# A change to a kernel

A Trainium2 kernel in raw Bass. Each change is traced through the code before it is run; then its result is given, and at the end why.

## The inputs

From the reference program:

~~~python
D_MODEL = 1024
BATCH = 1
SEQ = 1024
DEPTH = 1
DEC_BATCH = 8
DEC_SEQ = 1
PAST_LEN = 8192
PAGE_SIZE = 128
POOL_WIDTH = D_MODEL // 2
POOL_WINDOWS = (2, 4, 8, 16)
N_POOL_GROUPS = len(POOL_WINDOWS)
POOL_GROUP_DIM = POOL_WIDTH // N_POOL_GROUPS
POOL_STATE_LEN = max(POOL_WINDOWS) - 1
N_HEADS = 8
QK_NOPE_DIM = 64
QK_ROPE_DIM = 32
QK_HEAD_DIM = QK_NOPE_DIM + QK_ROPE_DIM
V_HEAD_DIM = 64
MLA_WIDTH = N_HEADS * V_HEAD_DIM
Q_LORA_RANK = 384
KV_LORA_RANK = 256
MIX_WIDTH = POOL_WIDTH + MLA_WIDTH
IN_WIDTH = POOL_WIDTH + Q_LORA_RANK + KV_LORA_RANK + QK_ROPE_DIM
D_FF = 2816
CONV_WIDTH = 3
CONV_STATE_LEN = CONV_WIDTH - 1
ROPE_BASE = 10000.0
RMS_EPS = 1e-6
Q_BLOCK = 128
kernel_name = "hymba_pool_mla_convffn_step"
~~~

The reference program's inputs, by name, type and shape:

~~~text
x_prompt: float32 [1, 1024, 1024]
x_sample: float32 [8, 1, 1024]
cache_ckv: float32 [1, 640, 128, 256]
cache_kpe: float32 [1, 640, 128, 32]
state_pool: float32 [1, 8, 15, 512]
state_conv: float32 [1, 8, 2, 2816]
page_table: int32 [8, 64]
g_mix: float32 [1, 1024]
w_in: float32 [1, 1024, 1184]
g_q_a: float32 [1, 384]
w_uq: float32 [1, 384, 768]
g_qn: float32 [1, 80]
g_kv_a: float32 [1, 256]
w_uk: float32 [1, 256, 8, 64]
g_kn: float32 [1, 80]
w_uv: float32 [1, 256, 8, 64]
w_pool: float32 [1, 4, 128, 128]
s_pool: float32 [1, 512]
g_out: float32 [1, 1024]
w_o: float32 [1, 1024, 1024]
g_ffn: float32 [1, 1024]
w_gate: float32 [1, 1024, 2816]
w_up: float32 [1, 1024, 2816]
conv_w: float32 [1, 3, 2816]
conv_b: float32 [1, 2816]
w_down: float32 [1, 2816, 1024]
~~~

## The kernel

This version passes the check below. Parts that the changes do not touch are left out, as marked.

~~~python
from contextlib import ExitStack
import math
import numpy as np
import concourse.bass as bass
from concourse import mybir
F32 = mybir.dt.float32
F32R = mybir.dt.float32r
I32 = mybir.dt.int32
ALU = mybir.AluOpType
ACT = mybir.ActivationFunctionType
AX = mybir.AxisListType
P = 128
D = 1024
DC = D // P
SEQ = 1024
NB = 8
PAST = 8192
# ... lines 18 to 20 left out
PT = NT - 1
PW = D // 2
WINDOWS = (2, 4, 8, 16)
HIST = max(WINDOWS) - 1
NH, DN, DR, DV = 8, 64, 32, 64
DH = DN + DR
HR = DR // 2
# ... lines 28 to 33 left out
EPS = 1e-6
SCALE = DH ** -0.5
ROPE_BASE = 10000.0
# ... lines 37 to 39 left out
def row_broadcast(ap, n):
    return bass.AP(ap.tensor, ap.offset, [[0, P], [1, n]])
# ... lines 42 to 55 left out
    def sb(self, name, shape, dt=F32, side="left"):
        return self.stack.enter_context(self.nc.sbuf_tensor(f"{self.tag}_{name}", shape, dt, side=side))
    def at(self, name, shape, dt, offset):
        return self.nc.alloc_sbuf_tensor_at(f"{self.tag}_{name}", shape, dt, offset=offset)
    def ps(self, name, shape, dt=F32):
        return self.stack.enter_context(self.nc.psum_tensor(f"{self.tag}_{name}", shape, dt))
    def sem(self, name):
        return SEMAPHORES.alloc(self.nc, f"{self.tag}_{name}")
POST = [(0, 1, 0) for _ in range(NT)]
class Steps:
    def __init__(self, eng, sem, base=None):
        self.eng, self.sem, self.n, self.base = eng, sem, 0, base
    def __call__(self, ins):
        self.n += 1
        ins.then_inc(self.sem, 1)
        self.wait(self.n)
    def mark(self, ins):
        self.n += 1
        ins.then_inc(self.sem, 1)
        return self.n
    def wait(self, n):
        self.eng.wait_ge(self.sem, n if self.base is None else self.base + n)
def newton_rsqrt(dve, step, out, mean, guess, tmp):
    step(dve.tensor_tensor(tmp, guess, guess, ALU.mult))
    step(dve.tensor_tensor(tmp, tmp, mean, ALU.mult))
    step(dve.tensor_scalar(tmp, tmp, -0.5, 1.5, ALU.mult, ALU.add))
    return dve.tensor_tensor(out, tmp, guess, ALU.mult)
# ... lines 83 to 104 left out
        rot = c.sb("rot", [P, 4, HR])
# ... lines 106 to 118 left out
        mean = keep.room[:, 5 * D + PW:6 * D].rearrange("p (g t) -> p g t", g=4)
# ... lines 120 to 124 left out
        keep.counts = c.at("counts", [P, 4, 16], F32, free_raw + 4480)
        averaged, counts_in = keep.averaged, keep.counts_in = c.sem("averaged"), c.sem("counts_in")
# ... lines 127 to 135 left out
        act_step, dve_step, pool_step = c.sem("act_step"), c.sem("dve_step"), c.sem("pool_step")
# ... lines 137 to 148 left out
        keep.projected, keep.u_out, keep.kpe_out, keep.state_kept = projected, u_out, kpe_out, state_kept
        keep.u_kept, keep.q_kept, keep.kv_kept, keep.w_kv_in = u_kept, q_kept, kv_kept, w_kv_in
        keep.q_turned, keep.kv_turned, keep.stored_kv = q_turned, kv_turned, stored_kv
        keep.roped, keep.w_lo_done, keep.pages_in = roped, w_lo_done, pages_in
# ... lines 153 to 514 left out
        self.nc, self.io, self.keep, self.T, self.out = nc, io, keep, tr, out
        self.w_uq = c.at("w_uq", [P, RQ // P, NH * DH], F32, keep.base)
        at, piece = keep.heads_at, 4 * DH
# ... lines 518 to 537 left out
        at = keep.spare_at
        lat_hi1 = c.at("lat_hi1", [P, 5, P], F32R, at)
        at += 4 * 5 * P
        self.ss = place("ss", [P, 2, NH])
        self.mean, self.log, self.guess, self.rs = (place(n, [P, 2 * NH]) for n in ("mean", "log", "guess", "rs"))
# ... lines 543 to 554 left out
        self.rot = spare[:, q_size:q_size + 4 * NH * HR].rearrange("p (n h d) -> p n h d", n=4, h=NH)
# ... lines 556 to 560 left out
        self.squared, self.summed, self.guessed = c.sem("squared"), c.sem("summed"), c.sem("guessed")
        self.q_scaled, self.k_ready, self.rotated = c.sem("q_scaled"), c.sem("k_ready"), c.sem("rotated")
        self.act_step, self.dve_step, self.pool_step = c.sem("act_step"), c.sem("dve_step"), c.sem("pool_step")
        self.gains = c.sem("gains")
        self.averaged, self.sample_d = keep.averaged, c.sem("sample_d")
        self.NCONST = 8
        keep.mask_in = c.sem("mask_in")
# ... lines 568 to 581 left out
        nc, io, keep, consts = self.nc, self.io, self.keep, self.consts
# ... lines 583 to 594 left out
        nc, keep, w_uk, w_uq = self.nc, self.keep, self.keep.w_uk, self.w_uq
# ... lines 596 to 638 left out
        nc, keep, T, number, units = self.nc, self.keep, self.T, self.number, self.units
# ... lines 640 to 691 left out
        nc, keep, G = self.nc, self.keep, 4 * DH
# ... lines 693 to 703 left out
        for sem in (self.keep.q_kept, self.keep.kv_kept):
# ... lines 705 to 711 left out
        nc, keep, T, number = self.nc, self.keep, self.T, self.number
        sq_q, sq_k, sq_e, kpe_ss, s_pool = self.sq_q, self.sq_k, self.sq_e, self.kpe_ss, self.s_pool
        step = Steps(act, self.act_step)
# ... lines 715 to 801 left out
        nc, keep = self.nc, self.keep
        sq_q, sq_k, kpe_ss, ss, mean, log, guess, rs = (self.sq_q, self.sq_k, self.kpe_ss, self.ss, self.mean, self.log,
                                                        self.guess, self.rs)
        g_row, q_nat, k_nat, s_sum = self.g_row, self.q_nat, self.k_nat, self.s_sum
        step = Steps(dve, self.dve_step)
# ... lines 807 to 882 left out
        nc, keep, q_nat, rot = self.nc, self.keep, self.q_nat, self.rot
        step = Steps(pool, self.pool_step)
# ... lines 885 to 899 left out
def attend_prompt(nc, io, keep):
    with ExitStack() as stack:
# ... lines 902 to 906 left out
        total = c.sb("total", [P, 2])
        inv = c.sb("inv", [P, 2])
        S = c.ps("S", [P, 2, SEQ])
        T = c.ps("T", [P, 2, 512])
        O = c.ps("O", [P, 2, 512])
        scored, masked, maxed, exped, normed = (c.sem(n) for n in ("scored", "masked", "maxed", "exped", "normed"))
# ... lines 913 to 916 left out
            c.sem("mirror_step"), c.sem("norm_guessed"), c.sem("arm_made"), c.sem("arm_guessed"), c.sem("mirror_made"))
# ... lines 918 to 927 stand in the diff
# ... lines 928 to 930 left out
        for n, (hp, i, e) in enumerate(items):
# ... lines 932 to 942 left out
        def _(sp):
            sp.dma_start(keep.mixed_dram[:, 0:4, :], keep.mixT[:, 0:4, :]).then_inc(keep.mixed_stored, 16)
            for hp in range(NH // 2):
                sp.wait_ge(out_kept, PT * (hp + 1))
                sp.dma_start(keep.mixed_dram[:, 4 + hp, 0:SEQ], keep.mixT[:, 4 + hp, 0:SEQ]).then_inc(keep.mixed_stored, 16)
        @block.gpsimd
        def _(pool):
            step = Steps(pool, mirror_step)
            first = keep.v_row[:, :, 0]
            gather(nc, io, keep, 0, (0,))
# ... lines 953 to 962 stand in the diff
            nc.gpsimd.tensor_tensor(keep.s_new[0:NB], mine, off, ALU.add)
            pool.wait_ge(norm_guessed, 1)
            step(newton_rsqrt(nc.gpsimd, step, stat[STEP], stat[SQUARE], stat[GUESS], stat[LOG]))
# ... lines 966 to 989 left out
            for ck in range(2):
                nc.gpsimd.tensor_tensor(keep.fresh[:, 0, ck, :].rearrange("p (h d) -> p h d", h=NH),
                                        keep.w_mirror.rearrange("p (h d) -> p h d", h=NH),
                                        keep.u[:, ck, 0, :].unsqueeze(2).to_broadcast([P, NH, DN]), ALU.mult)\
                  .then_inc(made_step, 1)
                pool.wait_ge(made_step, ck + 1)
                nc.gpsimd.tensor_tensor(keep.fresh[:, 0, ck, :], keep.fresh[:, 0, ck, :], keep.w_uk[:, ck, :], ALU.add)\
                  .then_inc(w_made, 1)
            for ck in range(2):
                pool.wait_ge(w_hi_set, ck + 1)
# ... lines 1000 to 1005 stand in the diff
# ... lines 1006 to 1014 left out
            def prepare(u):
# ... lines 1016 to 1018 left out
                if what == "w":
                    for j in range(4):
                        h, ck = divmod(4 * k + j, 2)
                        last = nc.tensor.transpose(t[0:DN, j * P:(j + 1) * P], keep.w_uk[:, ck, h * DN:(h + 1) * DN],
# ... lines 1023 to 1033 stand in the diff
                        for h in range(NH):
                            last = nc.tensor.matmul(t[:, (ck * NH + h) * NB:(ck * NH + h + 1) * NB], w_ukT[ck][:, h, :],
                                                    mirrorT[:, h, :], start=True, stop=True)
# ... lines 1037 to 1117 left out
        def _(act):
# ... lines 1119 to 1148 left out
            def keep_prepared(u):
# ... lines 1150 to 1152 left out
                if what == "w":
                    for ck in range(2):
# ... lines 1155 to 1165 stand in the diff
                last.then_inc(kept, 1)
            def split_w(ck):
                act.wait_ge(w_made, ck + 1)
                nc.scalar.activation(keep.w_hi[:, 0, ck, :], keep.fresh[:, 0, ck, :], ACT.Copy).then_inc(w_hi_set, 1)
# ... lines 1170 to 1186 left out
CHUNK = P * 8
CHUNKS = PAST // CHUNK
TILES = PAST // P
PAIRS = TILES // 2
WIDE = NH * DN
RING = CHUNKS * 3 // 2
RAWS = (TILES + 1) * NH
CELLS = RAWS + 2 * TILES * NH + TILES
EXTRA = 2 * D - CELLS
XS = 3
HALF_AT = tuple(n for n in range(19, PAIRS) if n != 28)
# ... lines 1198 to 1209 stand in the diff
            nc.gpsimd.indirect_dma_start(dst, None, rows, at).then_inc(keep.slot_in[s], 16)
def cache_and_merge(nc, io, keep):
    START, PACE = 36, 7
    with ExitStack() as stack:
        c = Ctx(nc, stack, "ca")
        slot_in = keep.slot_in
        lat, kpe = keep.lat, keep.kpe_ring
# ... lines 1217 to 1235 left out
        small = split + 8 * D
# ... lines 1237 to 1239 left out
        top_of = [small + 4 * EXTRA]
        def after(name, shape):
            n = 4 * int(np.prod(shape[1:]))
            top_of.append(top_of[-1] + (n + 31) // 32 * 32)
            return c.at(name, shape, F32, top_of[-2])
        cells = after("cells", [P, 2, CELLS])
# ... lines 1246 to 1256 stand in the diff
        peak = after("peak", [NH, 1])
# ... lines 1258 to 1268 stand in the diff
        eps, mix_mean, mix_log, mix_guess, r_mix, x_mean, x_log, x_guess, r_x1, ssx = (
# ... lines 1270 to 1275 left out
        TT, KP, CT = banks[:, 4:6, :], banks[:, 6, :], banks[:, 7, :]
        topT, spread = CT[0:NH, RK:RK + P], CT[:, RK + P:RK + P + NH]
        OUT, T = KS, TT
# ... lines 1279 to 1289 stand in the diff
        totalled = c.sem("totalled")
        top_turned, peaked, diag_set, top_spread = (c.sem("top_turned"), c.sem("peaked"), c.sem("diag_set"),
                                                    c.sem("top_spread"))
        complete, pool_step = c.sem("complete"), c.sem("pool_step")
        act_step, pe_summed = c.sem("act_step"), c.sem("pe_summed")
        kpe_squared = keep.kpe_squared = c.sem("kpe_squared")
        w_in, w_made, w_hi_set, w_step = (c.sem(n) for n in ("w_in", "w_made", "w_hi_set", "w_step"))
# ... lines 1297 to 1320 left out
        keep.half_done, keep.h_lo_done, keep.x1_half, keep.x1_stored = half_done, h_lo_done, x1_half, stored
        keep.tiles_stored = [16 * len(range(n, NT, XS)) for n in range(XS)]
# ... lines 1323 to 1326 left out
        def _(sp):
            def load_m(i):
# ... lines 1329 to 1342 stand in the diff
            for j in range(2 * DC):
                k, g = divmod(j, 2)
                if j >= 2:
                    sp.wait_ge(w_o_lo_done, j - 1)
# ... lines 1347 to 1352 stand in the diff
            for i in range(1, XS):
# ... lines 1354 to 1356 left out
            sp.wait_ge(complete, NB)
# ... lines 1358 to 1380 left out
        PARTS = ((0, TILES * 3 // 4), (TILES * 3 // 4, TILES))
        def sequences(eng, body, last=None):
            for b in range(NB):
                body(b % 2, b, b // 2)
        @block.gpsimd
        def _(pool):
            def chunk_sums(i):
                n = width(i)
                pool.wait_ge(mix_squared, i + 1)
# ... lines 1390 to 1437 stand in the diff
        @block.tensor
        def _(pe):
            def chunk_in(par, r, n):
                pe.wait_ge(slot_in[par * CHUNKS + n], r * 32 + 32)
# ... lines 1442 to 1461 left out
            def keys(par, b, n):
                pe.wait_ge(lo_done, b * PAIRS + n + 1)
                for t in range(2):
                    if n >= 1 or b > 0:
                        pe.wait_ge(scored, b * TILES + 2 * n + t - 1)
                    terms = [(x, w, ck) for ck in range(2) for x, w in ((hi, w_hi), (hi, w_lo), (lo, w_hi))]
                    for m, (x, w, ck) in enumerate(terms):
# ... lines 1469 to 1487 stand in the diff
                    pe.wait_ge(ctx_out, b)
                for t in range(TILES + 1):
                    q = t % 4
                    v = lat[par][t // 8][:, (t % 8) * RK:(t % 8 + 1) * RK] if t < TILES else keep.ckv_s[:]
                    last = nc.tensor.matmul(CT[q * 32:q * 32 + NH, 0:RK], probs[:, t, :], v, start=(t < 4),
                                            stop=(t >= TILES - 3))
                last.then_inc(weighted, 1)
            def sequence(par, b, r):
                first, final = (b == n for n in (0, NB - 1))
# ... lines 1497 to 1506 stand in the diff
                        spread_top(b - 1)
                    if n == 18 and not first:
                        weigh(1 - par, b - 1)
                    if n + 1 < PAIRS:
                        turn(par, b, r, n + 1)
# ... lines 1512 to 1526 stand in the diff
            def project(i, a):
# ... lines 1528 to 1612 left out
        def _(act):
            def sequence(par, b, r):
                later = b > 0
                for n in range(PAIRS):
                    act.wait_ge(turned, b * PAIRS + n + 1)
                    if n >= 2 or later:
                        act.wait_ge(keyed, b * TILES + 2 * n - 2)
                    nc.scalar.activation(hi[:, n % 2], TT[:, n % 2, :].rearrange("p (t c k) -> p t c k", t=2, c=2),
                                         ACT.Copy).then_inc(hi_done, 1)
                    if n == 3 and later:
                        guess_norms(b - 1)
                    if n == 27 and b == NB - 1:
                        guess_norms(b, 0, *PARTS[0])
                    if n == 16 and later:
                        exp(1 - par, b - 1)
                    if n >= 1:
                        squares(par, b, n - 1)
# ... lines 1630 to 1636 stand in the diff
                        if n in HALF_AT:
                            split_w_o(HALF_AT.index(n))
                        if n == 25:
                            square_mixed(0)
                        if n == 26:
                            split_mixed(0)
# ... lines 1643 to 1676 left out
            def hidden_hi(i):
# ... lines 1678 to 1680 left out
                if i == PT:
                    act.wait_ge(h_turned, 2 * i + 1)
                    nc.scalar.activation(keep.h_hi[:, :, SEQ:TOK], T[:, 0, 0:DC * NB].rearrange("p (c t) -> p c t", t=NB),
                                         ACT.Copy).then_inc(h_hi_done, 1)
                    return
                for u in range(2):
                    act.wait_ge(h_turned, 2 * i + u + 1)
# ... lines 1688 to 1698 stand in the diff
                  .then_inc(kpe_squared, 1)
            def squares(par, b, n):
                for t in range(2):
                    act.wait_ge(keyed, b * TILES + 2 * n + t + 1)
                    if n >= 1 or b > 0:
                        act.wait_ge(summed, b * TILES + 2 * n + t - 1)
                    nc.scalar.activation(SQ[:, t, :], KK[:, t, :], ACT.Square).then_inc(squared, 1)
            def split_w(b, ck):
                act.wait_ge(w_made, 2 * (b - 1) + ck + 1)
# ... lines 1708 to 1714 stand in the diff
                act.wait_ge(shifted, b + 1)
                if b > 0:
                    act.wait_ge(weighted, b)
                nc.scalar.activation(probs[:], raw[:, par], ACT.Exp).then_inc(probs_done, 1)
# ... lines 1719 to 1748 left out
        def _(dve):
# ... lines 1750 to 1758 left out
            def refresh_sum(b, ck):
                dve.wait_ge(w_step, 2 * (b - 1) + ck + 1)
                nc.vector.tensor_tensor(fresh[:, b % 2, ck, :], fresh[:, b % 2, ck, :], keep.w_uk[:, ck, :], ALU.add)\
                  .then_inc(w_made, 1)
            def refresh_lo(b, ck):
                dve.wait_ge(w_hi_set, 2 * (b - 1) + ck + 1)
# ... lines 1765 to 1777 stand in the diff
                    dve.wait_ge(hi_done, b * PAIRS + n + 1)
                    if n >= 2 or later:
                        dve.wait_ge(keyed, b * TILES + 2 * n - 2)
                    nc.vector.tensor_tensor(lo[:, n % 2], TT[:, n % 2, :].rearrange("p (t c k) -> p t c k", t=2, c=2),
                                            hi[:, n % 2].bitcast(F32), ALU.subtract).then_inc(lo_done, 1)
                    if n == 0 and later:
                        sums(1 - par, b - 1, PAIRS - 1)
                    if n in FRESH_AT and b < NB - 1:
# ... lines 1786 to 1799 stand in the diff
                        if n in HALF_AT:
                            split_w_o(HALF_AT.index(n))
                        if n == 28:
                            split_mixed(0)
# ... lines 1804 to 1870 left out
            def sums(par, b, n, tiles=(0, 1)):
                for t in tiles:
                    dve.wait_ge(squared, b * TILES + 2 * n + t + 1)
                    nc.vector.tensor_tensor(raw[:, par, 2 * n + t, :], KK[:, t, :].rearrange("p (h d) -> p h d", d=DN)[:, :, 0],
# ... lines 1875 to 1885 stand in the diff
            def tail(par, b, n):
                if n == TOP_AT:
                    dve.wait_ge(complete, b + 1)
                    nc.vector.tensor_reduce(top[:], raw[:, par].rearrange("p t h -> p h t"), AX.X, ALU.max)\
                      .then_inc(maxed, 1)
                elif n == PEAK_AT:
                    dve.wait_ge(top_turned, b + 1)
                    nc.vector.tensor_reduce(peak[:], topT, AX.X, ALU.max).then_inc(peaked, 1)
                    dve.wait_ge(peaked, b + 1)
                    nc.vector.tensor_scalar(diag[:], keep.ident[0:NH, 0:NH], peak[:], None, ALU.mult)\
                      .then_inc(diag_set, 1)
                elif n == SPREAD_AT:
                    dve.wait_ge(top_spread, b + 1)
                    nc.vector.tensor_copy(top_all[:], spread).then_inc(reduced, 1)
                elif n == TOTAL_AT:
                    dve.wait_ge(probs_done, b + 1)
                    nc.vector.tensor_reduce(keep.total[:, bass.ds(b, 1), :].rearrange("p o h -> p (o h)"),
                                            probs[:].rearrange("p t h -> p h t"), AX.X, ALU.add)\
                      .then_inc(totalled, 1)
                elif n == CTX_AT:
                    dve.wait_ge(weighted, b + 1)
# ... lines 1907 to 1918 stand in the diff
            nc.vector.memset(eps[:], EPS).then_inc(eps_set, 1)
# ... lines 1920 to 1954 left out
        self.nc, self.io, self.keep = nc, io, keep
        at, newc_size = keep.after_uv, (4 * FC * (2 + NB) + 31) // 32 * 32
        self.free = at + newc_size + 4 * FC * TOK
        keep.newc = c.at("newc", [P, FC, 2 + NB], F32, at)
        keep.gT = c.at("gT", [P, FC, TOK], F32, at + newc_size)
# ... lines 1960 to 1970 left out
        self.raw = (keep.gate_raw, up_raw[:])
        self.w_hi, self.w_lo = (gate_hi[:], up_hi[:]), (gate_lo[:], up_lo[:])
        self.gate, self.acc, self.sig = room[:, 0, :], room[:, 1, 0:TOK], room[:, 2, 0:TOK]
        self.rows = keep.gT[0:20, FC - 3:FC, :].rearrange("p c t -> p (c t)")[:, 0:FF]
# ... lines 1975 to 1985 left out
        keep.down_in = [c.sem(f"down_in{n}") for n in range(2)]
        keep.mlp = self
# ... lines 1988 to 1996 left out
        io, keep, rows = self.io, self.keep, self.rows
# ... lines 1998 to 2001 left out
        for par in range(2):
# ... lines 2003 to 2009 left out
        nc, keep, GU = self.nc, self.keep, (self.G, self.U)
        def product(kind, js):
            for k in range(DC):
                for n, (w, h) in enumerate(((self.w_hi, keep.h_hi), (self.w_hi, keep.h_lo), (self.w_lo, keep.h_hi))):
                    for j in js:
                        ins = nc.tensor.matmul(GU[kind][:, j, :], w[kind][:, k, :], h[:, k, j * F3:(j + 1) * F3],
                                               start=(k == 0 and n == 0), stop=(k == DC - 1 and n == 2))
            return ins
# ... lines 2018 to 2043 left out
        nc, keep = self.nc, self.keep
# ... lines 2045 to 2047 left out
        for sem, n in zip(keep.x1_stored, keep.tiles_stored):
# ... lines 2049 to 2070 left out
        nc, keep = self.nc, self.keep
# ... lines 2072 to 2075 left out
        for sem, n in zip(keep.x1_stored, keep.tiles_stored):
# ... lines 2077 to 2127 left out
    RING = 6
# ... lines 2129 to 2131 left out
        self.nc, self.io, self.keep = nc, io, keep
# ... lines 2133 to 2137 left out
        self.raw = [keep.down_raw[:, 0, :], keep.down_raw[:, 1, :]] + [more[:, n, :] for n in range(self.RING - 2)]
# ... lines 2139 to 2169 left out
        RING = self.RING
# ... lines 2171 to 2180 left out
        io, keep, y, y_s, RUNS = self.io, self.keep, self.y, self.y_s, self.RUNS
# ... lines 2182 to 2217 left out
        nc, keep, mlp, RUNS, GROUP = self.nc, self.keep, self.keep.mlp, self.RUNS, self.GROUP
# ... lines 2219 to 2262 left out
        nc, keep = self.nc, self.keep
# ... lines 2264 to 2274 left out
        nc, keep = self.nc, self.keep
# ... lines 2276 to 2286 left out
        nc, keep = self.nc, self.keep
# ... lines 2288 to 2325 left out
def program(nc, io):
    with ExitStack() as stack:
        c = Ctx(nc, stack, "keep")
        keep = Keep()
        SEMAPHORES.taken = []
        keep.slot_in = [nc.alloc_semaphore(f"keep_slot_in{n}") for n in range(2 * CHUNKS)]
        keep.mixed_stored = nc.alloc_semaphore("keep_mixed_stored")
# ... lines 2333 to 2338 stand in the diff
        keep.sub_row = c.sb("sub_row", [P, 1])
        keep.fold = c.sb("fold", [P, NH])
        keep.own = c.sb("own", [NB, NB, NH])
        keep.g_out = c.sb("g_out", [P, DC])
        keep.total = c.sb("total", [P, NB, NH])
        keep.ctx = c.sb("ctx", [P, NB, RK])
        keep.q_s = keep.ctx[0:NB].rearrange("p b c -> p (b c)")[:, NH * DH:2 * NH * DH].rearrange("p (h d) -> p h d", h=NH)
        rows = keep.ctx[0:NB].rearrange("p b c -> p (b c)")
        keep.v_row = rows[:, 0:NH * DN].rearrange("p (h d) -> p h d", h=NH)
        keep.mirror = rows[:, NH * DN:NH * DN + 11 * NH].rearrange("p (n h) -> p n h", h=NH)
        keep.scratch = rows[:, NH * DN + 11 * NH:NH * DN + 11 * NH + 2 * NB * NH]
        keep.w_row = rows[:, 2 * NH * DH:2 * NH * DH + NH * DN].rearrange("p (h d) -> p h d", h=NH)
        keep.w_uv = c.sb("w_uv", [P, RK // P, NH * DV])
        keep.w_mirror = keep.w_uv[:, 1, :]
        keep.after_uv = nc.sbuf_base
        keep.gate_raw = keep.w_uv[:].rearrange("p c (a n) -> p (c a) n", n=P)
        keep.down_raw = keep.ctx[:].rearrange("p (t a) c -> p t (a c)", t=2)
        with ExitStack() as attention:
            c = Ctx(nc, attention, "attn")
            keep.w_uk = c.sb("w_uk", [P, RK // P, NH * DN])
            keep.s_own = c.sb("s_own", [NB, NH])
            keep.pages = c.sb("pages", [P, PAST // CHUNK * NB], I32)
# ... lines 2361 to 2367 stand in the diff
            keep.spare_end = nc.sbuf_base
# ... lines 2369 to 2373 left out
                keep.kpe = c.sb("kpe", [P, NT, DR])
# ... lines 2375 to 2422 left out
    inv = np.float32(ROPE_BASE) ** (-np.arange(0, DR, 2, dtype=np.float32) / np.float32(DR))
# ... lines 2424 to 2452 left out
~~~

## The check

Each version is built for the chip and then run in the instruction-level simulator with its race detector on. The run must end, and the outputs must be finite and agree with the reference within bounds. A version can fail by a data race, a semaphore race, a deadlock, NaN or inf, wrong values, a read of memory that it has not written, or a refusal by the build. The simulator fills memory that was never written with NaN and refuses most reads of bytes that still belong to an earlier tile.

## Change 1, to the kernel above

~~~diff
--- before.py
+++ after.py
@@ -918,10 +918,9 @@
         reflect_step, reflected = c.sem("reflect_step"), c.sem("reflected")
         row_stored, mirror_logged = c.sem("row_stored"), c.sem("mirror_logged")
         stat = [keep.mirror[:, n, :] for n in range(COEF + 1)]
-        row_in, made_step, w_made, w_hi_set, rep_done, ckv_zeroed, ckv_in = (
-            c.sem(n) for n in ("row_in", "made_step", "w_made", "w_hi_set", "rep_done", "ckv_zeroed", "ckv_in"))
+        row_in, made_step, w_made, w_hi_set, q_stored, ckv_zeroed, ckv_in = (
+            c.sem(n) for n in ("row_in", "made_step", "w_made", "w_hi_set", "q_stored", "ckv_zeroed", "ckv_in"))
         w_ukT = [c.at(f"w_ukT{n}", [DN, NH, P], F32, keep.dead + 4 * D + 8 * D * n) for n in range(2)]
-        rep = c.at("rep", [NB, NH, 4, DR], F32, keep.dead + 36 * D)
         mirrorT = c.at("mirrorT", [DN, NH, NB], F32, keep.dead + 40 * D)
         mine, off = (keep.scratch[:, n * NB * NH:(n + 1) * NB * NH].rearrange("p (b h) -> p b h", h=NH) for n in range(2))
         items = [(hp, i if hp % 2 else PT - 1 - i, e) for hp in range(NH // 2) for i in range(PT)
@@ -953,10 +952,8 @@
             nc.gpsimd.memset(keep.ckv_s[:], 0.0).then_inc(ckv_zeroed, 1)
             pool.wait_ge(ckv_zeroed, 1)
             pool.dma_start(keep.ckv_s[0:NB, :], io["new_ckv_sample"][0, :, 0, :]).then_inc(ckv_in, 16)
-            nc.gpsimd.memset(keep.q_pe[:], 0.0)
+            pool.dma_start(keep.q_dram.rearrange("b (h d) -> b h d", h=NH), keep.q_s[:, :, DN:DH]).then_inc(q_stored, 16)
             step(nc.gpsimd.memset(keep.s_new[:], MASKED))
-            nc.gpsimd.tensor_copy(rep[:], keep.q_s[:, :, DN:DH].unsqueeze(2).to_broadcast([NB, NH, 4, DR]))\
-              .then_inc(rep_done, 1)
             step(nc.gpsimd.tensor_scalar(off, keep.own[:], 1.0, -MASKED, ALU.subtract, ALU.mult))
             step(nc.gpsimd.tensor_tensor(mine, keep.own[:], keep.s_own[:].unsqueeze(1).to_broadcast([NB, NB, NH]),
                                          ALU.mult))
@@ -1000,6 +997,7 @@
                 nc.gpsimd.tensor_tensor(keep.w_lo[:, 0, ck, :], keep.fresh[:, 0, ck, :],
                                         keep.w_hi[:, 0, ck, :].bitcast(F32), ALU.subtract)
             pool.wait_ge(ckv_in, 16)
+            pool.wait_ge(q_stored, 16)
         @block.tensor
         def _(pe):
             def score(n):
@@ -1023,11 +1021,9 @@
                                                    keep.ident[:])
                 elif what == "q":
                     pe.wait_ge(arm_made, 1)
-                    pe.wait_ge(rep_done, 1)
                     for h in range(NH):
-                        nc.tensor.transpose(t[0:DN, h * NB:(h + 1) * NB], keep.v_row[:, h, :], keep.ident[0:NB, 0:NB])
-                        last = nc.tensor.transpose(t[:, (NH + h) * NB:(NH + h + 1) * NB],
-                                                   rep[:, h].rearrange("b s d -> b (s d)"), keep.ident[0:NB, 0:NB])
+                        last = nc.tensor.transpose(t[0:DN, h * NB:(h + 1) * NB], keep.v_row[:, h, :],
+                                                   keep.ident[0:NB, 0:NB])
                 else:
                     pe.wait_ge(kept, number["q", 0] + 1)
                     for ck in range(2):
@@ -1155,11 +1151,7 @@
                         last = nc.scalar.activation(w_ukT[ck][:, 2 * k:2 * k + 2, :],
                                                     t[0:DN].rearrange("p (a c k) -> p a c k", a=2, c=2)[:, :, ck, :], ACT.Copy)
                 elif what == "q":
-                    nc.scalar.activation(mirrorT[:].rearrange("p h b -> p (h b)"), t[0:DN, 0:NH * NB], ACT.Copy)
-                    for s in range(4):
-                        rows = slice(DR * s, DR * (s + 1))
-                        last = nc.scalar.activation(keep.q_pe[rows, :, s, :],
-                                                    t[rows, NH * NB:2 * NH * NB].rearrange("p (h b) -> p b h", h=NH), ACT.Copy)
+                    last = nc.scalar.activation(mirrorT[:].rearrange("p h b -> p (h b)"), t[0:DN, 0:NH * NB], ACT.Copy)
                 else:
                     last = nc.scalar.activation(keep.u[:], t[:, 0:2 * NH * NB].rearrange("p (c h b) -> p c b h", c=2, h=NH),
                                                 ACT.Copy)
@@ -1198,12 +1190,17 @@
 FRESH_AT, SUM_AT, HI_AT, LO_AT = (17, 20), (18, 21), (20, 23), (22, 25)
 FOLD_AT, HEADS_AT, TURN_AT = 3, 4, 6
 TOP_AT, PEAK_AT, SPREAD_AT, TOTAL_AT, CTX_AT = 9, 11, 13, 17, 21
+MEAN_AT, RAW_AT, NORM_AT, OWN_AT, SHIFT_AT = 1, 2, 4, 5, 13
+GATHER_AT = {20: (0, 1), 22: (2,), 23: (3,), 25: (4,), 27: (5,), 28: (6,), 30: (7,)}
+PRODUCT_LAG = 2
 def gather(nc, io, keep, b, chunks):
     par = b % 2
     for n in chunks:
         s = par * CHUNKS + n
         if b >= 1 and n >= RING - CHUNKS:
-            nc.gpsimd.wait_ge(keep.kpe_squared, (b - 1) * CHUNKS + n - (RING - CHUNKS) + 1)
+            freed = (b - 1) * CHUNKS + n - (RING - CHUNKS) + 1
+            nc.gpsimd.wait_ge(keep.kpe_squared, freed)
+            nc.gpsimd.wait_ge(keep.product_made, 4 * freed)
         at = bass.IndirectOffsetOnAxis(ap=keep.index[:, b * CHUNKS + n:b * CHUNKS + n + 1], axis=0)
         for dst, name in ((keep.kpe_ring[:, (b * CHUNKS + n) % RING, :], "cache_kpe"), (keep.lat[par][n], "cache_ckv")):
             rows = io[name][0].rearrange("n (s k) c -> (n s) (k c)", k=8)
@@ -1246,11 +1243,15 @@
         cut = [0, RAWS, RAWS + TILES * NH, RAWS + 2 * TILES * NH, CELLS]
         raw, rot, ss = (cells[:, :, cut[n]:cut[n + 1]].rearrange("p a (t h) -> p a t h", h=NH) for n in range(3))
         kss = cells[:, :, cut[3]:cut[4]]
-        kpeT = after("kpeT", [P, 2, P])
+        product_at = top_of[-1]
+        ctx_turned = after("ctx_turned", [P, 2, P])
+        merged = after("merged", [P, 2, P])
         squares_at = top_of[-1]
         kpe_sq = after("kpe_sq", [P, 8, DR])
-        q_pe = after("q_pe", [P, 2, P])
-        mean = after("mean", [P, TILES, NH])
+        head_rows = after("head_rows", [P, TILES, NH])
+        products = [c.at(f"product{n}", [P, 2 * NH, DR], F32, at) for n, at in enumerate((product_at, squares_at + 4 * 8 * DR))]
+        q_row = [c.at("q_row_even", [P, NH * DR], F32, small)[:], keep.q_row_odd[:]]
+        assert 4 * NH * DR <= 4 * EXTRA
         guess, tmp = (keep.w_uv[:, n, :].rearrange("p (t h) -> p t h", h=NH) for n in range(2))
         top = after("top", [P, NH])
         top_all = after("top_all", [P, NH])
@@ -1258,11 +1259,11 @@
         diag = after("diag", [NH, NH])
         assert top_of[-1] <= nc.sbuf_top
         g_ffn = keep.w_uk[:].rearrange("p c n -> p (c n)")
-        ctxT = kpeT[:].rearrange("p g k -> p (g k)")[:, 0:2 * NH * NB].rearrange("p (c h b) -> p c h b", c=2, h=NH)
-        out = mean[0:NB].rearrange("p t h -> p (t h)")
+        ctxT = ctx_turned[:].rearrange("p g k -> p (g k)")[:, 0:2 * NH * NB].rearrange("p (c h b) -> p c h b", c=2, h=NH)
+        out = head_rows[0:NB].rearrange("p t h -> p (t h)")
         spare = kpe_sq[:].rearrange("p k d -> p (k d)")
-        own = q_pe[0:NB].rearrange("p a n -> p (a n)")[:, 0:NB * NH].rearrange("p (b h) -> p b h", h=NH)
-        total, inv = (q_pe[0:NB].rearrange("p a n -> p (a n)")[:, (NB + n) * NH:(NB + n + 1) * NH] for n in range(2))
+        own = merged[0:NB].rearrange("p a n -> p (a n)")[:, 0:NB * NH].rearrange("p (b h) -> p b h", h=NH)
+        total, inv = (merged[0:NB].rearrange("p a n -> p (a n)")[:, (NB + n) * NH:(NB + n + 1) * NH] for n in range(2))
         m_s = spare[:, 0:DC * NB].rearrange("p (k t) -> p k t", k=DC)
         m_s_hi = c.at("m_s_hi", [P, DC, NB], F32R, squares_at + 4 * DC * NB)
         m_s_lo = c.at("m_s_lo", [P, DC, NB], F32R, squares_at + 8 * DC * NB)
@@ -1279,11 +1280,12 @@
         SS = KP[:, 0:2 * P].rearrange("p (a n) -> p a n", a=2)
         F = CT[:, NB * NH:NB * NH + P].rearrange("p (b c h) -> p b c h", b=NB, c=2)
         L, OT, O = CT[:, 0:NB * NH], CT[:, 0:4 * NB], CT[0:NB, :]
-        q_set, cleared = c.sem("q_set"), c.sem("cleared")
+        w_set = c.sem("w_set")
+        q_in = [c.sem(f"q_in{n}") for n in range(2)]
+        product_made = keep.product_made = c.sem("product_made")
+        product_read = c.sem("product_read")
         turned, hi_done, lo_done = c.sem("turned"), c.sem("hi_done"), c.sem("lo_done")
         keyed, squared, summed, scored = c.sem("keyed"), c.sem("squared"), c.sem("summed"), c.sem("scored")
-        pe_turned, pe_kept, pe_scored, pe_out = (c.sem("pe_turned"), c.sem("pe_kept"), c.sem("pe_scored"),
-                                                 c.sem("pe_out"))
         averaged, guessed, maxed, reduced = c.sem("averaged"), c.sem("guessed"), c.sem("maxed"), c.sem("reduced")
         shifted, probs_done, weighted, ctx_out = (c.sem("shifted"), c.sem("probs_done"), c.sem("weighted"),
                                                   c.sem("ctx_out"))
@@ -1329,14 +1331,22 @@
                 sp.dma_start(m[i % 3][:], keep.mixed_dram[:, :, i * P:(i + 1) * P]).then_inc(m_in[i % 3], 16)
             def load_x(i):
                 sp.dma_start(x[i % XS][:], x_rows[i]).then_inc(x_in[i % XS], 16)
+            def load_q(b):
+                sp.dma_start(q_row[b % 2], row_broadcast(keep.q_dram[b:b + 1, :], NH * DR)).then_inc(q_in[b % 2], 16)
+            load_q(0)
+            load_q(1)
             for b in range(1, NB):
                 if b >= 2:
                     sp.wait_ge(w_made, 2 * (b - 1))
                     sp.wait_ge(complete, b - 1)
                 sp.dma_start(w_row, row_broadcast(keep.w_dram[b:b + 1, :], WIDE)).then_inc(w_in, 16)
+                if b >= 2:
+                    sp.wait_ge(product_made, (b - 1) * PAIRS)
+                    load_q(b)
             sp.wait_ge(w_made, 2 * (NB - 1))
             sp.dma_start(g_ffn, row_broadcast(io["g_ffn"], D)).then_inc(g_ffn_in, 16)
             sp.wait_ge(pe_summed, (NB - 1) * CHUNKS)
+            sp.wait_ge(product_made, (NB - 1) * PAIRS)
             sp.wait_ge(keep.mixed_stored, 16 * (1 + NH // 2))
             load_m(0)
             sp.wait_ge(probs_done, NB - 1)
@@ -1347,6 +1357,7 @@
                 sp.dma_start(w_raw[g][:], io["w_o"][0, k * P:(k + 1) * P, g * 512:(g + 1) * 512]).then_inc(w_o_in[g], 16)
             sp.wait_ge(summed, NB * TILES)
             sp.wait_ge(pe_summed, NB * CHUNKS)
+            sp.wait_ge(product_made, NB * PAIRS)
             load_m(1)
             load_x(0)
             load_m(2)
@@ -1390,48 +1401,91 @@
                 step(nc.gpsimd.tensor_tensor(msq[:, :, 0:2, 0:n], msq[:, :, 0:2, 0:n], msq[:, :, 2:4, 0:n], ALU.add))
                 nc.gpsimd.tensor_tensor(msq[:, :, 0, 0:n], msq[:, :, 0, 0:n], msq[:, :, 1, 0:n], ALU.add)\
                   .then_inc(chunks_added, 1)
-            def tail(b):
-                par = b % 2
-                if b >= 1:
+            step = Steps(pool, pool_step)
+            def product(b, u):
+                par, k, made = b % 2, 2 * (u % 4), b * PAIRS + u
+                if u == 0:
+                    pool.wait_ge(q_in[par], 16 * (b // 2 + 1))
+                if u % 4 == 0:
+                    pool.wait_ge(slot_in[par * CHUNKS + u // 4], 32 * (b // 2 + 1))
+                if made >= 2:
+                    pool.wait_ge(product_read, made - 1)
+                keys = kpe[:, (b * CHUNKS + u // 4) % RING, k * DR:(k + 2) * DR].rearrange("p (k d) -> p k d", d=DR)
+                nc.gpsimd.tensor_tensor(products[u % 2][:].rearrange("p (k h) d -> p k h d", h=NH),
+                                        keys.unsqueeze(2).to_broadcast([P, 2, NH, DR]),
+                                        q_row[par].rearrange("p (h d) -> p h d", d=DR).unsqueeze(1)
+                                        .to_broadcast([P, 2, NH, DR]), ALU.mult).then_inc(product_made, 1)
+            def tail_mean(b, a=0, z=TILES):
+                mean = ss[:, b % 2, a:z]
+                if b >= 1 and a == 0:
                     pool.wait_ge(shifted, b)
-                for n, (a, z) in enumerate(PARTS if b == NB - 1 else ((0, TILES),)):
-                    if n == 1:
-                        chunk_sums(0)
-                    pool.wait_ge(summed, b * TILES + z)
-                    pool.wait_ge(pe_summed, b * CHUNKS + z // 8)
-                    step(nc.gpsimd.tensor_tensor(mean[:, a:z], ss[:, par, a:z], kss[:, par, a:z].unsqueeze(2)
-                                                 .to_broadcast([P, z - a, NH]), ALU.add))
-                    nc.gpsimd.tensor_scalar(mean[:, a:z], mean[:, a:z], 1.0 / DH, EPS, ALU.mult, ALU.add)\
-                      .then_inc(averaged, 1)
-                    pool.wait_ge(scored, b * TILES + z)
-                    pool.wait_ge(pe_out, b * CHUNKS + z // 8)
-                    step(nc.gpsimd.tensor_tensor(raw[:, par, a:z], raw[:, par, a:z], rot[:, par, a:z], ALU.add))
-                    pool.wait_ge(averaged, b + 1 + n)
-                    pool.wait_ge(guessed, b + 1 + n)
-                    step(newton_rsqrt(nc.gpsimd, step, guess[:, a:z], mean[:, a:z], guess[:, a:z], tmp[:, a:z]))
-                    step(nc.gpsimd.tensor_tensor(raw[:, par, a:z], raw[:, par, a:z], guess[:, a:z], ALU.mult))
-                nc.gpsimd.tensor_copy(raw[:, par, TILES, :], keep.s_new[:, b, :]).then_inc(complete, 1)
-                if b == NB - 1:
-                    chunk_sums(1)
+                pool.wait_ge(summed, b * TILES + z)
+                pool.wait_ge(pe_summed, b * CHUNKS + z // 8)
+                step(nc.gpsimd.tensor_tensor(mean, mean, kss[:, b % 2, a:z].unsqueeze(2)
+                                             .to_broadcast([P, z - a, NH]), ALU.add))
+                nc.gpsimd.tensor_scalar(mean, mean, 1.0 / DH, EPS, ALU.mult, ALU.add).then_inc(averaged, 1)
+            def tail_raw(b, a=0, z=TILES):
+                pool.wait_ge(scored, b * TILES + z)
+                pool.wait_ge(product_read, b * PAIRS + z // 2)
+                step(nc.gpsimd.tensor_tensor(raw[:, b % 2, a:z], raw[:, b % 2, a:z], rot[:, b % 2, a:z], ALU.add))
+            def tail_norm(b, part=0, a=0, z=TILES):
+                pool.wait_ge(averaged, b + 1 + part)
+                pool.wait_ge(guessed, b + 1 + part)
+                step(newton_rsqrt(nc.gpsimd, step, guess[:, a:z], ss[:, b % 2, a:z], guess[:, a:z], tmp[:, a:z]))
+            def tail_scale(b, a=0, z=TILES):
+                step(nc.gpsimd.tensor_tensor(raw[:, b % 2, a:z], raw[:, b % 2, a:z], guess[:, a:z], ALU.mult))
+            def tail_own(b):
+                nc.gpsimd.tensor_copy(raw[:, b % 2, TILES, :], keep.s_new[:, b, :]).then_inc(complete, 1)
+            def tail_shift(b):
                 pool.wait_ge(reduced, b + 1)
-                nc.gpsimd.tensor_tensor(raw[:, par], raw[:, par], top_all[:].unsqueeze(1)
+                nc.gpsimd.tensor_tensor(raw[:, b % 2], raw[:, b % 2], top_all[:].unsqueeze(1)
                                         .to_broadcast([P, TILES + 1, NH]), ALU.subtract).then_inc(shifted, 1)
-            step = Steps(pool, pool_step)
-            def paced(b):
-                for n in range(CHUNKS):
-                    pool.wait_ge(summed, (b - 1) * TILES + START + PACE * n // 2)
-                    gather(nc, io, keep, b, (n,))
+            def paced(b, n):
+                pool.wait_ge(summed, (b - 1) * TILES + START + PACE * n // 2)
+                gather(nc, io, keep, b, (n,))
+            def sequence(par, b, r):
+                for n in range(PAIRS):
+                    if b == 0 and n % 4 == 0 and 4 <= n < 4 * (CHUNKS - 2):
+                        pool.wait_ge(summed, 2 * n)
+                        gather(nc, io, keep, 0, (n // 4 + 2,))
+                    product(b, n)
+                    if b >= 1:
+                        if n == MEAN_AT:
+                            tail_mean(b - 1)
+                        if n == RAW_AT:
+                            tail_raw(b - 1)
+                        if n == NORM_AT:
+                            tail_norm(b - 1)
+                        if n == OWN_AT:
+                            tail_scale(b - 1)
+                            tail_own(b - 1)
+                        if n == SHIFT_AT:
+                            tail_shift(b - 1)
+                    if b + 1 < NB and n in GATHER_AT:
+                        if GATHER_AT[n][0] == 0:
+                            if b == 0:
+                                pool.wait_ge(keep.mixed_stored, 16 * (1 + NH // 2))
+                            else:
+                                pool.wait_ge(weighted, b)
+                        for k in GATHER_AT[n]:
+                            paced(b + 1, k)
+                    if b == NB - 1 and n == 26:
+                        tail_mean(b, *PARTS[0])
+                        tail_raw(b, *PARTS[0])
+                    if b == NB - 1 and n == 29:
+                        tail_norm(b, 0, *PARTS[0])
+                        tail_scale(b, *PARTS[0])
             gather(nc, io, keep, 0, (1, 2))
-            for n in range(3, CHUNKS):
-                pool.wait_ge(summed, TILES // CHUNKS * (n - 2))
-                gather(nc, io, keep, 0, (n,))
-            pool.wait_ge(keep.mixed_stored, 16 * (1 + NH // 2))
-            paced(1)
-            for b in range(NB):
-                tail(b)
-                if b + 2 < NB:
-                    pool.wait_ge(weighted, b + 1)
-                    paced(b + 2)
+            sequences(pool, sequence)
+            chunk_sums(0)
+            b = NB - 1
+            tail_mean(b, *PARTS[1])
+            tail_raw(b, *PARTS[1])
+            tail_norm(b, 1, *PARTS[1])
+            tail_scale(b, *PARTS[1])
+            tail_own(b)
+            chunk_sums(1)
+            tail_shift(b)
             for i in range(2, NT):
                 chunk_sums(i)
             down.gpsimd(pool)
@@ -1469,19 +1523,6 @@
                         last = nc.tensor.matmul(KK[:, t, :], x[:, n % 2, t, ck, :], w[:, par, ck, :],
                                                 start=(m == 0), stop=(m == 5))
                     last.then_inc(keyed, 1)
-            def turn_rotary(par, b, n):
-                if n >= 1 or b > 0:
-                    pe.wait_ge(pe_out, b * CHUNKS + n)
-                for g in range(2):
-                    last = nc.tensor.transpose(KP[:, g * P:(g + 1) * P],
-                                               kpe[:, (b * CHUNKS + n) % RING, g * P:(g + 1) * P], keep.ident[:])
-                last.then_inc(pe_turned, 1)
-            def rotary(par, b, n):
-                pe.wait_ge(pe_kept, b * CHUNKS + n + 1)
-                for g in range(2):
-                    last = nc.tensor.matmul(KP[:, (2 + g) * P:(3 + g) * P], kpeT[:, g, :], q_pe[:, par, :],
-                                            start=True, stop=True)
-                last.then_inc(pe_scored, 1)
             def weigh(par, b):
                 pe.wait_ge(probs_done, b + 1)
                 if b > 0:
@@ -1497,10 +1538,8 @@
                 if first:
                     turn(par, b, r, 0)
                 for n in range(PAIRS):
-                    if n == 0:
-                        pe.wait_ge(q_set, b + 1)
-                    if n % 4 == 0:
-                        turn_rotary(par, b, n // 4)
+                    if n == 0 and not first:
+                        pe.wait_ge(w_set, b)
                     if n == 11 and not first:
                         turn_top(b - 1)
                     if n == 13 and not first:
@@ -1512,15 +1551,11 @@
                     elif not final:
                         turn(1 - par, b + 1, r + par, 0)
                     keys(par, b, n)
-                    if n % 4 == 1:
-                        rotary(par, b, n // 4)
             def sum_squares(i):
                 n = width(i)
                 pe.wait_ge(chunks_added, i + 1)
                 if i >= 1:
                     pe.wait_ge(mix_averaged, i)
-                else:
-                    pe.wait_ge(pe_kept, NB * CHUNKS)
                 for a in range(2):
                     last = nc.tensor.matmul(SS[0:n, a, :], msq[:, a, 0, 0:n], keep.ones[:], start=True, stop=True)
                 last.then_inc(mix_summed, 1)
@@ -1630,7 +1665,7 @@
                     elif later:
                         squares(1 - par, b - 1, PAIRS - 1)
                     if n % 4 == 0:
-                        rotary_turned(par, b, n // 4)
+                        square_rotary(par, b, n // 4)
                     if b < NB - 1 and n in HI_AT:
                         split_w(b + 1, HI_AT.index(n))
                     if b == NB - 1:
@@ -1688,11 +1723,8 @@
                     nc.scalar.activation(keep.h_hi[:, 4 * u:4 * u + 4, i * P:i * P + n],
                                          T[:, u, :].rearrange("p (c t) -> p c t", t=P)[:, :, 0:n],
                                          ACT.Copy).then_inc(h_hi_done, 1)
-            def rotary_turned(par, b, n):
-                act.wait_ge(pe_turned, b * CHUNKS + n + 1)
-                if n >= 1 or b > 0:
-                    act.wait_ge(pe_scored, b * CHUNKS + n)
-                nc.scalar.activation(kpeT[:].rearrange("p g k -> p (g k)"), KP[:, 0:2 * P], ACT.Copy).then_inc(pe_kept, 1)
+            def square_rotary(par, b, n):
+                act.wait_ge(slot_in[par * CHUNKS + n], 32 * (b // 2 + 1))
                 if n >= 1 or b > 0:
                     act.wait_ge(pe_summed, b * CHUNKS + n)
                 nc.scalar.activation(kpe_sq[:].rearrange("p k d -> p (k d)"), kpe[:, (b * CHUNKS + n) % RING, :], ACT.Square)\
@@ -1708,7 +1740,7 @@
                 nc.scalar.activation(w_hi[:, b % 2, ck, :], fresh[:, b % 2, ck, :], ACT.Copy).then_inc(w_hi_set, 1)
             def guess_norms(b, part=0, a=0, z=TILES):
                 act.wait_ge(averaged, b + 1 + part)
-                nc.scalar.activation(tmp[:, a:z], mean[:, a:z], ACT.Ln).then_inc(act_step, 1)
+                nc.scalar.activation(tmp[:, a:z], ss[:, b % 2, a:z], ACT.Ln).then_inc(act_step, 1)
                 act.wait_ge(act_step, b + 1 + part)
                 nc.scalar.activation(guess[:, a:z], tmp[:, a:z], ACT.Exp, scale=-0.5).then_inc(guessed, 1)
             def exp(par, b):
@@ -1765,13 +1797,7 @@
                 last = nc.vector.tensor_tensor(w_lo[:, b % 2, ck, :], fresh[:, b % 2, ck, :],
                                                w_hi[:, b % 2, ck, :].bitcast(F32), ALU.subtract)
                 if ck == 1:
-                    last.then_inc(q_set, 1)
-            def queries(par, b):
-                if b > 1:
-                    dve.wait_ge(pe_scored, b * CHUNKS - CHUNKS)
-                return nc.vector.tensor_scalar(q_pe[:, par, 0:4 * NH],
-                                               keep.q_pe[:, bass.ds(b, 1)].rearrange("p o s h -> p (o s h)"),
-                                               1.0, None, ALU.mult)
+                    last.then_inc(w_set, 1)
             def sequence(par, b, r):
                 later = b > 0
                 for n in range(PAIRS):
@@ -1786,14 +1812,16 @@
                         refresh(b + 1, FRESH_AT.index(n))
                     if n in SUM_AT and b < NB - 1:
                         refresh_sum(b + 1, SUM_AT.index(n))
-                    if n == LO_AT[0] and b < NB - 1:
-                        queries(1 - par, b + 1)
                     if n in LO_AT and b < NB - 1:
                         refresh_lo(b + 1, LO_AT.index(n))
                     if n >= 1:
                         sums(par, b, n - 1)
+                    if n >= PRODUCT_LAG:
+                        rotary_scores(par, b, n - PRODUCT_LAG)
+                    elif later:
+                        rotary_scores(1 - par, b - 1, PAIRS - PRODUCT_LAG + n)
                     if n % 4 == 3:
-                        rotary_scores(par, b, n // 4)
+                        rotary_sums(par, b, n // 4)
                     if later:
                         tail(1 - par, b - 1, n)
                     if b == NB - 1:
@@ -1875,11 +1903,11 @@
                                             keep.coef[:, b, :], ALU.mult).then_inc(scored, 1)
                     nc.vector.tensor_reduce(ss[:, par, 2 * n + t, :], SQ[:, t, :].rearrange("p (h d) -> p h d", d=DN),
                                             AX.X, ALU.add).then_inc(summed, 1)
-            def rotary_scores(par, b, n):
-                dve.wait_ge(pe_scored, b * CHUNKS + n + 1)
-                nc.vector.tensor_copy(rot[:, par, 8 * n:8 * n + 8, :].rearrange("p (g s) h -> p g (s h)", g=2),
-                                      KP[:, 2 * P:4 * P].rearrange("p (g k) -> p g k", g=2)[:, :, 0:4 * NH])\
-                  .then_inc(pe_out, 1)
+            def rotary_scores(par, b, u):
+                dve.wait_ge(product_made, b * PAIRS + u + 1)
+                nc.vector.tensor_reduce(rot[:, par, 2 * u:2 * u + 2, :].rearrange("p t h -> p (t h)"), products[u % 2][:],
+                                        AX.X, ALU.add).then_inc(product_read, 1)
+            def rotary_sums(par, b, n):
                 dve.wait_ge(kpe_squared, b * CHUNKS + n + 1)
                 nc.vector.tensor_reduce(kss[:, par, 8 * n:8 * n + 8], kpe_sq[:], AX.X, ALU.add)\
                   .then_inc(pe_summed, 1)
@@ -1907,12 +1935,11 @@
                     nc.vector.tensor_scalar(keep.ctx[:, bass.ds(b, 1), :].rearrange("p o c -> p (o c)"), CT[:, 0:RK],
                                             1.0, None, ALU.mult).then_inc(ctx_out, 1)
             step = Steps(dve, dve_step)
-            nc.vector.memset(q_pe[:], 0.0).then_inc(cleared, 1)
             nc.vector.memset(CT[:], 0.0)
-            dve.wait_ge(cleared, 1)
-            queries(0, 0).then_inc(q_set, 1)
             sequences(dve, sequence)
             sums(1, NB - 1, PAIRS - 1)
+            for u in range(PAIRS - PRODUCT_LAG, PAIRS):
+                rotary_scores(1, NB - 1, u)
             for j in range(len(HALF_AT), 2 * DC):
                 split_w_o(j)
             steps = Steps(dve, add_step)
@@ -2333,6 +2360,7 @@
         keep.mixed_dram = nc.dram_tensor("mixed_scratch", (P, MIX // P, TOK), F32, kind="Internal").ap()
         keep.w_dram = nc.dram_tensor("mirror_scratch", (NB, NH * DN), F32, kind="Internal").ap()
         keep.coef_dram = nc.dram_tensor("coef_scratch", (NB, NH), F32, kind="Internal").ap()
+        keep.q_dram = nc.dram_tensor("rotary_scratch", (NB, NH * DR), F32, kind="Internal").ap()
         keep.x_dram = nc.dram_tensor("x_scratch", (NT, P, D), F32, kind="Internal").ap()
         keep.ident = c.sb("ident", [P, P])
         keep.ones = c.sb("ones", [P, P])
@@ -2361,7 +2389,7 @@
             keep.index = c.sb("index", [P, PAST // CHUNK * NB], I32)
             keep.spare_at = nc.sbuf_base
             keep.s_new = c.sb("s_new", [P, NB, NH])
-            keep.q_pe = c.sb("q_pe", [P, NB, 4, NH])
+            keep.q_row_odd = c.sb("q_row_odd", [P, NH * DR])
             keep.u = c.sb("u", [P, 2, NB, NH])
             keep.coef = c.sb("coef", [P, NB, NH])
             keep.ckv_s = c.sb("ckv_s", [P, RK])
~~~

### Trace

1. Hunks in order.
- `attend_prompt`: `rep` and `rep_done` go; `q_stored` comes. Pool stores `keep.q_s[:, :, DN:DH]` to `keep.q_dram` and waits at its end. PE "q" makes only the `v_row` transposes; ACT writes only `mirrorT`.
- Constants and `gather`: new schedule, extra wait on `product_made`.
- Layout: `ctx_turned`, `merged`, `kpe_sq`, `head_rows`, two `products`, two `q_row`; `mean` becomes `ss` in place.
- Semaphores: `w_set`, `q_in`, `product_made`, `product_read` replace `q_set`, `cleared` and four `pe_*`.
- SP: `load_q`, three waits on `product_made`.
- Pool: `product` and a tail cut up by pair index.
- PE: rotary work leaves KP; `q_set` becomes `w_set`.
- ACT: `square_rotary` waits on `slot_in`.
- DVE: `rotary_scores` per pair, `rotary_sums` per chunk; `queries` and the `q_pe` memset go.
- `program`: `q_dram`, `q_row_odd`.

2. Bytes. `products[0]` is 16*32*4 = 2048 at `product_at`, exactly `ctx_turned` (1024) plus `merged` (1024). `products[1]` starts 1024 after `squares_at`, just past `kpe_sq`, and fills `head_rows` (64*8*4 = 2048). Old total 1024+1024+1024+2048 equals the new one. `m_s_lo` ends at 768 of `kpe_sq`'s 1024. `q_row_odd` is 1024 bytes, as was `q_pe` (8*4*8*4). CELLS = 520+1024+64 = 1608, EXTRA = 440, so 1760 bytes lie before `cells` and the even row needs 1024. The layout closes.

3. Who writes the query rows? `q_s` stands where `rep` read it. The store is followed by `pool.wait_ge(q_stored, 16)` before Pool's part ends, so the DRAM bytes have landed. `q_dram` is [8, 256]; the source view is [8, 8, 32]. `row_broadcast(keep.q_dram[b:b+1, :], NH * DR)` reads one row into 128 partitions. `q_s` occupies columns 768 to 1535 of the ctx rows; `mirror` and `scratch` end at 728 and `w_row` starts at 1536, so neighbouring writes miss the source. Lines 966 to 989 are left out and cannot be checked further.

4. Is a query row overwritten while in use? `load_q(b)` waits for `(b - 1) * PAIRS`. For b=2 that is 32, all products of b=0, the last even reader. For b=7 it is 192, through b=5. `q_in[par]` gets 16 per load, and product b waits 16*(b//2+1): b=0 16, b=2 32, b=7 64. Load b on a semaphore starts only after products that needed load b-2, so two loads never share the count.

5. Arithmetic. Pair u of a chunk takes k = 2*(u%4), columns k*32 to (k+2)*32, hence tokens k and k+1. The output is (k h) d, reduced over d into tiles 2u and 2u+1. The old layout put tile 4g+s at column (4g+s)*32, the same map. Both inputs broadcast by step 0 over three free dims, as many as the `msq` add uses on Pool. Everything is SBUF, which GPSIMD may read; the reduce is on VectorE, 16 results of 32 elements.

6. Product buffers. Product `made` waits `product_read >= made - 1`, which covers read index made-2, the former user of its parity slot. First: made=2 waits 1. At (b=1,u=0), made=32 waits 31, and the read of index 30 occurs at DVE n=0 through `PAIRS - PRODUCT_LAG + n`. made=33 waits 32, read at DVE n=1. Last: made=255 waits 254, index 253 is u=29, read at DVE n=31. The two after the loop read u=30 and 31. All reads follow global order, and 32 is even, so parity holds.

7. Ring overwrite. Index b*8+n reuses slot index (b-1)*8+n-4. For b=1, n=4 `freed` is 1, and the new wait is 4, all products of chunk 0; for n=7 it is 16. For n<4 and b>=2 the old user belongs to b-2: its products have been read and its squares summed before the paced `summed` values of b-1 are reached. This closes the new kpe reader.

8. Can Pool and DVE block each other? DVE at n needs product n-2. Pool at n=20 waits summed 36 then 39 (pair 19, DVE n=20, needing product 17 before it). n=22 waits 43 (pair 21), n=23 waits 46, n=25 waits 50, n=27 waits 53. n=28 waits 57, tile 56 of pair 28, summed at DVE n=29; DVE n=28 needs only product 26, already issued. n=30 waits 60, pair 29, DVE n=30. In b=0, n=4 waits summed 8 (DVE n=4, before its product 2) and n=20 waits 40. Chunks 3 to 7 thereby arrive before PE turns them. No cycle here.

9. Tail cycle. Pool n=1 waits all sums of b-1, completed at DVE n=0; n=2 needs `product_read` 32b, reached at DVE n=1. ACT n=3 takes `averaged`; Pool n=4 takes `guessed`, with product 4 needing index 2 read at DVE n=4, which ACT can feed after n=3. `complete` comes at n=5, DVE wants it at 9. Pool n=13 waits `reduced`, made at DVE n=13 from PE n=13, needing only product 11. ACT n=16 exp, PE n=18 weigh, Pool n=20 `weighted >= b` follow. In b=7, n=26 waits product_read 224+24, index 23, read at DVE n=25; ACT n=27 then guesses, and n=29 finishes. The closing part waits 256, provided by the trailing loop. SP reaches `load_q(b)` after `complete` b-1, posted in sequence b-1 at n=5, before it is needed.

10. In-place mean. `ss[:, par]` is averaged after `summed`, read by ACT after `averaged`, and by Newton after both waits. The next DVE writes to that parity come two sequences later, after DVE waited on `complete` in the sequence between. `kss` and `rot` follow the same chain.

11. Removed waits. Did `q_set` also order `nc.vector.memset(CT[:], 0.0)`? PE first touches CT at n=11 of b=1. Before that it waits `w_set >= 1`, incremented by a DVE instruction far behind the memset on a queue the Trainium skill calls strict FIFO, after many waited results. For `w_lo`, the old count b+1 included one initial increment, so `w_set >= b` is equivalent. KP has no rotary user left, so `sum_squares(0)` needs no `pe_kept`.

12. Late overlays. `load_m(0)` waits 224 products and pe_summed 56, so even row and ring data of b=6 are finished; `load_m(1)`, `load_x(0)` and `load_m(2)` wait 256. `own`, `total` and `ctxT` lie on `products[0]`; the code that fills them is left out, but results of b=7 require `complete`, which follows `product_read` 256. `q_row_odd` stays live through b=7, longer than `keep.q_pe` was; no printed line writes its range in that time. The homes of `msq` and `w_raw` are left out.

13. Weighing. No fault was found. The riskiest new access is Pool's read of the kpe ring beside gathers and late loads, closed by `nc.gpsimd.wait_ge(keep.product_made, 4 * freed)` and SP's waits at 224 and 256. The remaining risk is an unseen overlay on the longer-lived query rows. The forecast is that the version passes.

Verdict before the run: it passes the check (chance of passing: 82 in 100).

### Result

The version passed the check. It also gave the right result on a Trainium2 chip.

## Why change 1 passed

A near version failed with a data race:

~~~text
RaceCondition: Single-core race (core 0)
WRITE(ca_m0_5479) without proper synchronization with prior op READ(cache_kpe_3182) which is Pool instruction #650, but this WRITE is only synchronized with Pool instructions through #649. The current op is SDMA packets on HWDGE queue of SP (qSPDynamicHW) engines 0,1,2,3,4,5,6,7,8,9,10,11,12,13,14,15 (#75 on engine 0).
Prior Instruction I-6980 :  PL TensorTensor wait:S[ca_product_read]>=221 out=[dt.float32@ca_product0_5499_set:[[512, 128], [1, 512]]] in=[dt.float32@cache_kpe_3182_set+1920:[[3072, 128], [32, 2], [0, 8], [1, 32]], dt.float32@ca_q_row_even_5501_set:[[256, 128], [0, 2], [1, 256]]] op=AluOpType.mult  update:S[ca_product_made]++1
[cut]
~~~

From that version to this one:

~~~diff
--- before.py
+++ after.py
@@ -1347,4 +1347,5 @@
             sp.dma_start(g_ffn, row_broadcast(io["g_ffn"], D)).then_inc(g_ffn_in, 16)
             sp.wait_ge(pe_summed, (NB - 1) * CHUNKS)
+            sp.wait_ge(product_made, (NB - 1) * PAIRS)
             sp.wait_ge(keep.mixed_stored, 16 * (1 + NH // 2))
             load_m(0)
@@ -1357,4 +1358,5 @@
             sp.wait_ge(summed, NB * TILES)
             sp.wait_ge(pe_summed, NB * CHUNKS)
+            sp.wait_ge(product_made, NB * PAIRS)
             load_m(1)
             load_x(0)
~~~

It could most easily have broken at SP's late loads, which land on the cache ring while Pool now reads it directly.

In the near version `load_m(0)` waited for `pe_summed` at 7*8 = 56. DVE reaches that at n=31 of b=6, in `rotary_sums`, just after `rotary_scores` with u = 31-2 = 29. So it vouches for products only through index 192+29 = 221. Products 222 and 223 are read by DVE in sequence 7.

The message agrees. The Pool reader waits `ca_product_read` >= 221, so made = 222, b=6, u=30. Its offset +1920 is slot (48+7)%12 = 7, 7*256 + 4*32. SP is ordered only through Pool #649, and the reader is #650.

`sp.wait_ge(product_made, (NB - 1) * PAIRS)` demands all 224 products before `load_m(0)`. The added `sp.wait_ge(product_made, NB * PAIRS)` does the same at 256 for the group from `load_m(1)`, where `pe_summed` 64 alone vouches only through index 253. No run shows whether this second wait is needed: SP's `w_o` loop before it waits `w_o_lo_done` up to 14, and DVE calls `split_w_o` for j = 12 and 13 only after the trailing `rotary_scores` of u = 30 and 31. The body of `split_w_o` is left out, so it cannot be read from the page whether that wait already covers products 254 and 255.

The deciding rule, from the code and the message: a write over a buffer must be ordered after its last reader, and `pe_summed` trails that reader's work by two products.

The trace in hindsight. The forecast was right. Step 12 decided it: it sets `load_m(0)` behind "224 products and pe_summed 56" and the later loads behind 256. Step 13 names the same access, Pool's reads of the ring beside late loads, as the riskiest. The trace did not work out that `pe_summed` alone stops at index 221, which is why the new wait before `load_m(0)` is needed. Steps 3 and 12 leaned on left-out lines, for writers of the ctx rows, the fill of `own`, `total` and `ctxT`, and the homes of `msq` and `w_raw`; the pass settles these for the simulator, and the correct chip result found no harm there.

To carry over. When a second engine starts reading a buffer that a later DMA overwrites, find which of its reads the DMA's existing waits really cover, and subtract any software-pipeline lag such as `PRODUCT_LAG` from that count.
